# Two-layer transformer with mixed sequence branches and a routed mixture of experts

A Trainium2 kernel in raw Bass, and a series of changes to it. Each change is traced through the code, then its result is given.

The kernel runs two layers in `nc.Fori(0, DEPTH)`, with one block of five engine programs per layer, and ends with a final norm. In the expert part GpSimd scatters the normalised rows into `xslots`, and blocks of 80 rows are loaded alternately into XR[0] and XR[1]. PE transposes each block and applies the gate, up and down weights from a six-slot ring, while other engines evacuate PSUM and store results to `yslots`. Experts with more than 80 rows continue in overflow blocks, and GpSimd then gathers rows into YG[0] to YG[7], which the vector engine adds into X3. Semaphores order all of this: those made by `sem(...)` are cleared by the barrier after each layer, while `scattered` and `gathered` keep counting across layers.

## The inputs

The reference program's inputs, by name, type and shape:

~~~text
x: float32 [1, 512, 1024]
norm1_g: float32 [2, 1024]
w_in: float32 [2, 1024, 3072]
rwkv_mu: float32 [2, 1024]
rwkv_w0: float32 [2, 256]
rwkv_w2: float32 [2, 64, 256]
rwkv_a0: float32 [2, 256]
rwkv_a2: float32 [2, 64, 256]
rwkv_g2: float32 [2, 128, 256]
rwkv_kk: float32 [2, 256]
rwkv_ka: float32 [2, 256]
rwkv_rk: float32 [2, 4, 64]
rwkv_ln_g: float32 [2, 256]
rwkv_ln_b: float32 [2, 256]
sgu_ln_g: float32 [2, 256]
sgu_ln_b: float32 [2, 256]
sgu_w: float32 [2, 4, 128, 128]
sgu_b: float32 [2, 4, 128]
diff_lq1: float32 [2, 32]
diff_lk1: float32 [2, 32]
diff_lq2: float32 [2, 32]
diff_lk2: float32 [2, 32]
diff_subln_g: float32 [2, 64]
w_out: float32 [2, 1024, 1024]
norm2_g: float32 [2, 1024]
router_group_w: float32 [2, 1024, 4]
router_group_b: float32 [2, 4]
router_expert_w: float32 [2, 1024, 32]
router_expert_b: float32 [2, 32]
moe_w_gate: float32 [2, 32, 1024, 512]
moe_w_up: float32 [2, 32, 1024, 512]
moe_w_down: float32 [2, 32, 512, 1024]
final_g: float32 [1024]
~~~

## The kernel

This version passes the check below. Parts that the changes do not touch are left out, as marked.

~~~python
import math
from contextlib import ExitStack
import concourse.bass as bass
from concourse import mybir
import numpy as np
F32 = mybir.dt.float32
I32 = mybir.dt.int32
U8 = mybir.dt.uint8
ALU = mybir.AluOpType
ACT = mybir.ActivationFunctionType
AX = mybir.AxisListType
P = 128
SEQ, D, DEPTH = 512, 1024, 2
NT = SEQ // P
KD = D // P
HEADS, HD, GW = 4, 64, 256
NE, GROUPS, EPG, FF = 32, 4, 8, 512
KF = FF // P
CAP = 80
NOV = (2 * SEQ - NE) // CAP
ROWS = (NE + NOV) * CAP
NR = GROUPS + NE
BN = 512
NEG = -1.0e30
RMS_EPS, SUBLN_EPS, LN_EPS, RWKV_LN_EPS = 1e-6, 1e-5, 1e-5, 64e-5
LOG_DECAY = -math.exp(-0.5)
LEVELS = [1, 2, 4, 8, 16, 32, 64]
def layout(fields):
    at, out = 0, {}
    for name, n in fields:
        out[name] = (at, n)
        at += n
    return out, at
CF, NCF = layout([("ident", P), ("causal", P), ("unit", 4 * P), ("head", P), ("ones", P),
                  ("cosA", NT * 8), ("sinA", NT * 8), ("cosD", NT * 4), ("sinD", NT * 4),
                  ("down4", GROUPS), ("down8", EPG), ("slot0", NE), ("hop", NE), ("blocks", NOV)])
PC, NPC = layout([("g1", KD), ("mu", 8), ("w0", 2), ("a0", 2), ("kk", 2), ("ka", 2), ("rk", 2),
                  ("lng", 2), ("lnb", 2), ("sgub", HEADS)])
PR, NPR = layout([("sgug", GW), ("sgub", GW), ("subln", HD), ("lq1", 32), ("lk1", 32), ("lq2", 32),
                  ("lk2", 32), ("lam", 1), ("oml", 1), ("rb", NR)])
def build(nc, x, w_in, w_out, pcol, prow, w2a2, g2, sguT, router, norm2_g, w_gate, w_up, w_down,
          final_g, cf, cm, out):
    ctx, of_layer = ExitStack(), ExitStack()
    with ctx:
        def sb(name, n, dt=F32):
            return ctx.enter_context(nc.sbuf_tensor(name, [P, n], dt))
        def view(t, lo, n, pat=None, **kw):
            v = t[:, lo:lo + n]
            return v.rearrange(pat, **kw) if pat else v
        sems = []
        def sem(name):
            sems.append(of_layer.enter_context(nc.semaphore(name)))
            return sems[-1]
        X = sb("X", NT * D)
        XNTb = sb("XNT", KD * SEQ)
        RING = sb("RING", 6 * 4096)
        TOK = sb("TOK", 4 * 2048)
        XSb = sb("XS", 8 * SEQ)
        SC = sb("SCAN", 4096)
        CFs = sb("CF", NCF)
        CMs = sb("CM", 14 * P, U8)
        PCs = sb("PCOL", NPC)
        PRs = sb("PROW", NPR)
        OMU = sb("OMU", 8)
        OKA = sb("OKA", 2)
        RT = sb("ROUTER", KD * NR)
        SM = sb("SMALL", 300)
        IDX = sb("IDX", 8, I32)
        WT = sb("WT", 8)
        OVI = sb("OVI", NOV + 1, I32)
        PSALL = ctx.enter_context(nc.psum_tensor("banks", [P, 8 * BN], F32))
        PS = [PSALL[:, i * BN:(i + 1) * BN] for i in range(8)]
        def cst(name):
            lo, n = CF[name]
            return CFs[:, lo:lo + n]
        def pc(name, i):
            return PCs[:, PC[name][0] + i:PC[name][0] + i + 1]
        def pr(name):
            lo, n = PR[name]
            return PRs[:, lo:lo + n]
        X3 = X[:, :].rearrange("p (i d) -> p i d", i=NT)
        XNT = XNTb[:, :].rearrange("p (k t) -> p k t", k=KD)
        QKT = view(XNTb, 0, 2048, "p (j t) -> p j t", j=4)
        PB = view(XNTb, 2048, 2048, "p (b m t) -> p b m t", b=2, m=2)
        MT = view(XNTb, 0, 3072, "p (j t) -> p j t", j=6)
        SLOT = [RING[:, s * 4096:(s + 1) * 4096] for s in range(6)]
        SC0 = 3 * 4096
        XN = view(RING, SC0, 4096, "p (i d) -> p i d", i=NT)
        WORK = [view(RING, SC0 + 516 * i, 516) for i in range(7)]
        UB = view(RING, SC0, 4096, "p (u n) -> p u n", u=8)
        DB = view(RING, SC0 + 4096, 1024, "p (u n) -> p u n", u=8)
        EB = view(RING, SC0 + 5120, 1024, "p (u n) -> p u n", u=8)
        MB = view(RING, SC0 + 6144, 1024, "p (u n) -> p u n", u=8)
        TT = view(RING, SC0 + 7168, 1536, "p (w m n) -> p w m n", w=3, m=4)
        ZB = view(RING, SC0 + 8704, 128)
        SA = view(RING, SC0 + 8832, 128)
        ST = view(RING, SC0 + 8960, 128)
        PT = view(RING, SC0 + 9088, 1024, "p (b t) -> p b t", b=2)
        Y = view(RING, SC0 + 10112, 1024, "p (c t) -> p c t", c=2)
        W2A2 = view(RING, SC0 + 11136, 256)
        G2 = view(RING, SC0 + 11392, 256)
        SGT = view(RING, SC0 + 11648, 512, "p (h t) -> p h t", h=HEADS)
        TK = [view(TOK, b * 2048, 2048, "p (i n) -> p i n", i=NT) for b in range(4)]
        QKV = {"A": TK[0], "D": TK[2]}
        VAD, UV = TK[1], TK[3]
        XS = XSb[:, :].rearrange("p (g t) -> p g t", g=8)
        AR = view(SC, 0, 2048, "p (c m w t) -> p c m w t", c=2, m=4, w=2)
        BT = view(SC, 2048, 1024, "p (c t) -> p c t", c=2)
        KT = view(SC, 3072, 1024, "p (c t) -> p c t", c=2)
        G2ROW = view(SC, 0, D)
        XN2 = view(TOK, 0, 4096, "p (i d) -> p i d", i=NT)
        XR = [view(TOK, 4096 + b * 1024, 1024) for b in range(2)]
        XT = [view(TOK, 6144 + b * KD * CAP, KD * CAP, "p (k s) -> p k s", k=KD) for b in range(2)]
        HS = [view(XSb, b * 320, KF * CAP, "p (k s) -> p k s", k=KF) for b in range(2)]
        HT = [view(XSb, 640 + b * 320, KF * CAP, "p (k s) -> p k s", k=KF) for b in range(2)]
        YS = [view(XSb, 1280 + b * 1024, 1024) for b in range(2)]
        YG = [view(TOK, n * 1024, 1024) for n in range(8)]
        RW = view(XSb, 3328, 768)
        small_at = [0]
        def small(n):
            lo = small_at[0]
            small_at[0] += n
            assert small_at[0] <= 300
            return SM[:, lo:lo + n]
# ... lines 125 to 130 left out
        xslots = nc.dram_tensor("x_slots", (ROWS, D), F32).ap()
        yslots = nc.dram_tensor("y_slots", (ROWS, D), F32).ap()
        xs_e = xslots.rearrange("(e s) d -> e s d", s=CAP)
        ys_e = yslots.rearrange("(e s) d -> e s d", s=CAP)
        wg_v = w_gate.rearrange("l e (p k) f -> (l e) p (k f)", p=P)
        wu_v = w_up.rearrange("l e (p k) f -> (l e) p (k f)", p=P)
        wd_v = w_down.rearrange("l e (k p) d -> (l e) p k d", p=P)
        const_in = ctx.enter_context(nc.semaphore("const_in"))
        slots_zeroed = ctx.enter_context(nc.semaphore("slots_zeroed"))
        zero_tile = ctx.enter_context(nc.semaphore("zero_tile"))
        masks_made = ctx.enter_context(nc.semaphore("masks_made"))
        scattered = ctx.enter_context(nc.semaphore("scattered"))
        gathered = [ctx.enter_context(nc.semaphore(f"gathered{n}")) for n in range(8)]
        with nc.Block() as block:
            @block.sync
            def _(sp):
                sp.dma_start(X3, x.rearrange("b (i p) d -> p (b i) d", p=P)).then_inc(const_in, 16)
                sp.dma_start(CFs[:, :], cf).then_inc(const_in, 16)
                sp.dma_start(RING[:, 0:14 * P], cm).then_inc(const_in, 16)
                sp.wait_ge(const_in, 48)
            @block.vector
            def _(dve):
                dve.wait_ge(const_in, 48)
                nc.vector.tensor_copy(CMs[:, :], RING[:, 0:14 * P]).then_inc(masks_made, 1)
            @block.gpsimd
            def _(pool):
                nc.gpsimd.memset(XR[0], 0.0).then_inc(zero_tile, 1)
                pool.wait_ge(zero_tile, 1)
                for e in range(0, NE + NOV, 4):
                    pool.dma_start(xs_e[e:e + 4, :, :].rearrange("e s d -> s e d"),
                                   XR[0][0:CAP, None, :].to_broadcast([CAP, 4, D])).then_inc(slots_zeroed, 16)
                for e in range(NE, NE + NOV, 4):
                    pool.dma_start(ys_e[e:e + 4, :, :].rearrange("e s d -> s e d"),
                                   XR[0][0:CAP, None, :].to_broadcast([CAP, 4, D])).then_inc(slots_zeroed, 16)
                pool.wait_ge(slots_zeroed, 16 * ((NE + 2 * NOV) // 4))
        params_in = sem("params_in")
        g2row_in = sem("g2row_in")
        slot_full = [sem(f"slot_full{s}") for s in range(6)]
        prep_done = sem("prep_done")
        n1_squares, n1_scaled = sem("n1_squares"), sem("n1_scaled")
        n1_turned = sem("n1_turned")
        n1_copied_a, n1_copied_v = sem("n1_copied_a"), sem("n1_copied_v")
        proj_ps, xs_scaled, xs_mixed, proj_copied = sem("proj_ps"), sem("xs_scaled"), sem("xs_mixed"), sem("proj_copied")
        lora_in = sem("lora_in")
        vec, gp, root_in, root_out = sem("vec"), sem("gp"), sem("root_in"), sem("root_out")
        cs_ready, exps_ready, scan_in, kk_sq = sem("cs_ready"), sem("exps_ready"), sem("scan_in"), sem("kk_sq")
        gelu_done, sgu_v, sgu_ps, sgu_w = sem("gelu_done"), sem("sgu_v"), sem("sgu_ps"), sem("sgu_w")
        roped = {m: sem(f"roped{m}") for m in "AD"}
        mix = {}
        for m in "AD":
            mix[m] = {n: sem(f"{n}{m}") for n in (
                "qk_ps", "qk_copied", "scores", "maxed", "exped", "probs", "pt_ps", "pt_copied", "o_ps", "o_done",
                "eye", "prod_ps", "prod_masked", "turn_ps", "turned", "m1_ps", "m1_copied",
                "de_ps", "de_merged", "z_ps", "z_copied", "sa_ps", "sa_copied", "y_ps", "y_copied", "s_ps", "s_done",
                "fin_in", "fin_ps", "fin_sq", "y_done")}
        mixed_done, mt_ps, mt_a, mt_v = sem("mixed_done"), sem("mt_ps"), sem("mt_a"), sem("mt_v")
        res_ps, res_added = sem("res_ps"), sem("res_added")
        n2_squares, n2_scaled, n2_turned, n2_copied_a, n2_copied_v = (
            sem("n2_squares"), sem("n2_scaled"), sem("n2_turned"), sem("n2_copied_a"), sem("n2_copied_v"))
        logits, exp_in, exp_done, chosen, ranks, routed = sem("logits"), sem("exp_in"), sem("exp_done"), sem("chosen"), sem("ranks"), sem("routed")
        route_in = sem("route_in")
        xt_ps, xt_copied = sem("xt_ps"), sem("xt_copied")
        gate_ps, up_ps, gated, hidden = sem("gate_ps"), sem("up_ps"), sem("gated"), sem("hidden")
        y2_ps, y2_copied, y2_stored = sem("y2_ps"), sem("y2_copied"), [sem("y2_stored0"), sem("y2_stored1")]
        ov_go, ov_in, ov_turn, ov_turned, ov_gu, ov_silu, ov_hid, ov_y, ov_out, ov_st, ov_end = (
            sem(f"ov_{n}") for n in ("go", "in", "turn", "turned", "gu", "silu", "hid", "y", "out", "st", "end"))
        combined = sem("combined")
        rows_full, rows_sent = [sem("rows_full0"), sem("rows_full1")], sem("rows_sent")
        lam_in, sgu_done = sem("lam_in"), sem("sgu_done")
        RSTEPS = ["P", "T"] + [("L", n) for n in range(1, 7)] + [("C", m) for m in range(4)] + ["F"]
        USTEPS = 18
        def half_steps():
            r, u = 0, 0
            while r < len(RSTEPS) or u < USTEPS:
                if r < len(RSTEPS):
                    yield "rwkv", RSTEPS[r]
                    r += 1
                for _ in range(2 if r % 2 else 1):
                    if u < USTEPS:
                        yield "attn", u
                        u += 1
        HALVES = [(0, "A"), (1, "D")]
        PROJ = ([("b", g) for g in range(8)] + [("t", (0, i)) for i in range(NT)] + [("l", n) for n in range(6)]
                + [("t", (1, i)) for i in range(NT)] + [("n", c) for c in range(2)]
                + [("t", (b, i)) for b in range(2, 4) for i in range(NT)])
        def copied(*group):
            return PROJ.index(group) - 7
        BLOCK_USED = [4, 8] + [PROJ.index(("t", (b, NT - 1))) + 1 for b in range(4)]
        MT_OF = {0: 0, 1: 1, 4: 2, 5: 3, 6: 4, 7: 5}
        unit_of = [(i, h) for i in range(NT) for h in range(HEADS)]
        with nc.Fori(0, DEPTH) as layer:
            with nc.Block() as block:
                @block.sync
                def _(sp):
                    one = bass.ds(layer, 1)
                    for dst, src in ((PCs[:, :], pcol[one].rearrange("a p n -> p (a n)")),
                                     (PRs[:, :], prow[one, :].to_broadcast([P, NPR])),
                                     (W2A2, w2a2[one].rearrange("a p n -> p (a n)")),
                                     (G2, g2[one].rearrange("a p n -> p (a n)")),
                                     (SGT, sguT[one].rearrange("a p h t -> p (a h) t")),
                                     (RT[:, :], router[one].rearrange("a p n -> p (a n)"))):
                        sp.dma_start(dst, src).then_inc(params_in, 16)
                    for n in range(6):
                        if n >= 3:
                            sp.wait_ge(proj_ps, BLOCK_USED[n - 3])
                        sp.dma_start(SLOT[n % 3], w_in[one, n].rearrange("a p n -> p (a n)")).then_inc(slot_full[n % 3], 16)
                    for n in range(2):
                        sp.wait_ge(proj_ps, BLOCK_USED[n + 3])
                        sp.dma_start(SLOT[n], w_out[one, n].rearrange("a p n -> p (a n)")).then_inc(slot_full[n], 16)
                    def load(e, h, waits):
                        for m, v in enumerate((wg_v, wu_v, wd_v)):
                            s = (2 + 3 * h + m) % 6
                            sp.wait_ge(*waits[m])
                            src = v[bass.ds(layer * NE + e, 1)]
                            if m < 2:
                                sp.dma_start(SLOT[s], src.rearrange("a p n -> p (a n)")).then_inc(slot_full[s], 16)
                            else:
                                sp.dma_start(SLOT[s].rearrange("p (k d) -> p k d", k=KF),
                                             src.rearrange("a p k d -> p (a k) d")).then_inc(slot_full[s], 16)
                    load(0, 0, [(proj_ps, BLOCK_USED[5]), (mixed_done, 1), (mixed_done, 1)])
                    sp.dma_start(G2ROW, norm2_g[one, :].to_broadcast([P, D])).then_inc(g2row_in, 16)
                    load(1, 1, [(res_ps, 8), (res_ps, 8), (res_ps, 8)])
                    def load_rows(e, h):
                        sp.dma_start(XR[h][0:CAP, :], xs_e[bass.ds(e, 1)].rearrange("a s d -> s (a d)")).then_inc(rows_full[h], 16)
                    sp.wait_ge(rows_sent, 1)
                    load_rows(0, 0)
                    load_rows(1, 1)
                    with sp.Fori(1, NE // 2) as i:
                        for h in range(2):
                            e = 2 * i + h
                            sp.wait_ge(xt_ps, e - 1)
                            load_rows(e, h)
                            load(e, h, [(gate_ps, e - 1), (up_ps, e - 1), (y2_ps, e - 1)])
                    sp.wait_ge(xt_ps, NE - 1)
                    load_rows(NE, 0)
                    sp.wait_ge(routed, 1)
                    nov = sp.value_load(OVI[0:1, NOV:NOV + 1], min_val=0, max_val=NOV)
                    with sp.If(nov > 0):
                        with sp.Fori(0, nov) as j:
                            sp.wait_ge(ov_go, j + 1)
                            e = sp.value_load(OVI[0:1, bass.ds(j, 1)], min_val=0, max_val=NE - 1)
                            w = layer * NE + e
                            sp.dma_start(SLOT[0], wg_v[bass.ds(w, 1)].rearrange("a p n -> p (a n)")).then_inc(ov_in, 16)
                            sp.dma_start(SLOT[1], wu_v[bass.ds(w, 1)].rearrange("a p n -> p (a n)")).then_inc(ov_in, 16)
                            sp.dma_start(SLOT[2].rearrange("p (k d) -> p k d", k=KF),
                                         wd_v[bass.ds(w, 1)].rearrange("a p k d -> p (a k) d")).then_inc(ov_in, 16)
                            sp.dma_start(XR[1][0:CAP, :], xs_e[bass.ds(j + NE, 1)].rearrange("a s d -> s (a d)")).then_inc(ov_in, 16)
                            sp.wait_ge(ov_out, j + 1)
                            sp.dma_start(ys_e[bass.ds(j + NE, 1)].rearrange("a s d -> s (a d)"), YS[0][0:CAP, :]).then_inc(ov_st, 16)
                            sp.wait_ge(ov_st, 16 * (j + 1))
                            sp.sem_inc(ov_go, 1)
                    sp.sem_inc(ov_end, 1)
                @block.tensor
                def _(pe):
# ... lines 285 to 517 left out
                    M = RW[:, 0:NT * NE].rearrange("p (i e) -> p i e", i=NT)
# ... lines 519 to 527 left out
                    def turn_rows(src, done):
                        rows = src[0:CAP, :].rearrange("s (p k) -> s p k", k=KD)
                        for k in range(KD):
                            last = tr(PS[k // 4][:, (k % 4) * CAP:(k % 4 + 1) * CAP], rows[:, :, k], ident[0:CAP, 0:CAP])
                        last.then_inc(done, 1)
                    def gate_or_up(w, bank, xt):
                        w = w.rearrange("p (k n) -> p k n", k=KD)
                        for f in range(KF):
                            for k in range(KD):
                                last = mm(bank[:, f * CAP:(f + 1) * CAP], w[:, k, f * P:(f + 1) * P], xt[:, k, :], start=(k == 0), stop=(k == KD - 1))
                        return last
                    def down(w, ht):
                        w = w.rearrange("p (k d) -> p k d", k=KF)
                        for n in range(2):
                            for k in range(KF):
                                last = mm(PS[6 + n][0:CAP, :], ht[:, k, :], w[:, k, n * BN:(n + 1) * BN], start=(k == 0), stop=(k == KF - 1))
                        return last
                    pe.wait_ge(route_in, 1)
                    pe.wait_ge(rows_full[0], 16)
                    turn_rows(XR[0], xt_ps)
                    full0 = (3, 3, 2, 0, 0, 0)
                    with pe.Fori(0, NE // 2) as i:
                        for h in range(2):
                            e = 2 * i + h
                            sg, su, sd = [(2 + 3 * h + m) % 6 for m in range(3)]
                            pe.wait_ge(xt_copied, e + 1)
                            pe.wait_ge(slot_full[sg], 16 * (i + full0[sg] + 1))
                            pe.wait_ge(hidden, e + 1)
                            gate_or_up(SLOT[sg], PS[2 + h], XT[h]).then_inc(gate_ps, 1)
                            pe.wait_ge(slot_full[su], 16 * (i + full0[su] + 1))
                            gate_or_up(SLOT[su], PS[4 + h], XT[h]).then_inc(up_ps, 1)
                            if h == 0:
                                pe.wait_ge(rows_full[1], 16 * (i + 1))
                            else:
                                pe.wait_ge(rows_full[0], 16 * (i + 2))
                            turn_rows(XR[1 - h], xt_ps)
                            pe.wait_ge(hidden, e + 3)
                            pe.wait_ge(slot_full[sd], 16 * (i + full0[sd] + 1))
                            pe.wait_ge(y2_copied, e + 1)
                            down(SLOT[sd], HT[h]).then_inc(y2_ps, 1)
                    pe.wait_ge(xt_copied, NE + 1)
                    pe.wait_ge(y2_ps, NE)
                    pe.sem_inc(ov_go, 1)
                    nov = pe.value_load(OVI[0:1, NOV:NOV + 1], min_val=0, max_val=NOV)
                    with pe.If(nov > 0):
                        pe.wait_ge(y2_copied, NE + 1)
                        with pe.Fori(0, nov) as j:
                            pe.wait_ge(ov_in, 64 * (j + 1))
                            turn_rows(XR[1], ov_turn)
                            pe.wait_ge(ov_turned, j + 1)
                            gate_or_up(SLOT[0], PS[2], XT[1])
# ... lines 579 to 583 left out
                def _(act):
                    ac = nc.scalar.activation
                    roots = [0]
                    def root(t):
                        roots[0] += 1
                        act.wait_ge(root_in, roots[0])
                        ac(t, t, ACT.Sqrt).then_inc(root_out, 1)
# ... lines 591 to 707 left out
                    with act.Fori(0, NE // 2) as i:
                        for h in range(2):
# ... lines 710 to 715 left out
                            act.wait_ge(y2_copied, e + 2)
                            act.dma_start(ys_e[bass.ds(e, 1)].rearrange("a s d -> s (a d)"), YS[h][0:CAP, :]).then_inc(y2_stored[h], 16)
                    nov = act.value_load(OVI[0:1, NOV:NOV + 1], min_val=0, max_val=NOV)
                    for h in range(2):
# ... lines 720 to 728 left out
                def _(dve):
                    V = nc.vector
                    count, roots = [0], [0]
                    def link(ins):
                        count[0] += 1
                        ins.then_inc(vec, 1)
                        dve.wait_ge(vec, count[0])
                    def rstd(out, ss, scale, eps):
                        V.tensor_scalar(out, ss, scale, eps, ALU.mult, ALU.add).then_inc(root_in, 1)
                        roots[0] += 1
                        dve.wait_ge(root_out, roots[0])
                        link(V.reciprocal(out, out))
# ... lines 741 to 800 left out
                    link(V.tensor_tensor(UV[:, :, GW:], UV[:, :, GW:], pr("sgug")[:, None, :].to_broadcast([P, NT, GW]), ALU.mult))
                    V.tensor_tensor(UV[:, :, GW:], UV[:, :, GW:], pr("sgub")[:, None, :].to_broadcast([P, NT, GW]), ALU.add).then_inc(sgu_v, 1)
                    dve.wait_ge(lam_in, 2)
                    link(V.tensor_tensor(lamt[:, 2:3], lamt[:, 0:1], lamt[:, 1:2], ALU.subtract))
# ... lines 805 to 908 left out
                    for i in range(NT):
                        link(V.tensor_tensor(o[:, i], o[:, i], d3[:, i, :, None].to_broadcast([P, HEADS, HD]), ALU.mult))
                    for i in range(NT):
                        link(V.tensor_tensor(o[:, i], o[:, i], pr("subln")[:, None, :].to_broadcast([P, HEADS, HD]), ALU.mult))
                    dve.sem_inc(mixed_done, 1)
                    for j in range(1, 6, 2):
                        dve.wait_ge(mt_ps, j + 1)
# ... lines 916 to 931 left out
                    L = rv(0, NT * NR).rearrange("p (i n) -> p i n", i=NT)
                    link(V.tensor_tensor(L, PS[0][:, 0:NT * NR].rearrange("p (i n) -> p i n", i=NT),
                                         pr("rb")[:, None, :].to_broadcast([P, NT, NR]), ALU.add))
                    def first_max(vals, n, down, top, hot):
                        t3 = top[:, :, None]
                        wide = [P, NT, n]
                        link(V.tensor_reduce(top, vals, AX.X, ALU.max))
                        link(V.tensor_tensor(hot, vals, t3.to_broadcast(wide), ALU.is_equal))
                        link(V.tensor_tensor(hot, hot, down[:, None, :].to_broadcast(wide), ALU.mult))
                        link(V.tensor_reduce(rv(760, 4), hot, AX.X, ALU.max))
                        link(V.tensor_tensor(hot, hot, rv(760, 4)[:, :, None].to_broadcast(wide), ALU.is_equal))
                    gl = L[:, :, 0:GROUPS]
                    gtop, ghot = rv(144, 4), rv(148, 16).rearrange("p (i n) -> p i n", i=NT)
                    first_max(gl, GROUPS, cst("down4"), gtop, ghot)
                    gexp = rv(640, 16).rearrange("p (i n) -> p i n", i=NT)
                    V.tensor_tensor(gexp, gl, gtop[:, :, None].to_broadcast([P, NT, GROUPS]), ALU.subtract).then_inc(exp_in, 1)
                    pg = rv(164, 128).rearrange("p (i g e) -> p i g e", i=NT, g=GROUPS)
                    for i in range(NT):
                        link(V.tensor_tensor(pg[:, i], L[:, i, GROUPS:].rearrange("p (g e) -> p g e", g=GROUPS),
                                             ghot[:, i, :, None].to_broadcast([P, GROUPS, EPG]), ALU.mult))
                    el = rv(292, 32).rearrange("p (i e) -> p i e", i=NT)
                    link(V.tensor_reduce(el, rv(164, 128).rearrange("p (i g e) -> p i e g", i=NT, g=GROUPS), AX.X, ALU.add))
# ... lines 954 to 967 left out
                    for i in range(NT):
                        gh = ghot[:, i, :, None].to_broadcast([P, GROUPS, EPG])
                        link(V.tensor_tensor(O1[:, i], gh, h1[:, i, None, :].to_broadcast([P, GROUPS, EPG]), ALU.mult))
                        link(V.tensor_tensor(O2[:, i], gh, h2[:, i, None, :].to_broadcast([P, GROUPS, EPG]), ALU.mult))
                    V.tensor_tensor(rv(0, 128), rv(396, 128), rv(164, 128), ALU.add).then_inc(chosen, 1)
                    dve.wait_ge(ranks, 1)
# ... lines 974 to 981 left out
                    link(V.scalar_tensor_tensor(hop, hop, float(CAP), cst("hop"), ALU.mult, ALU.add))
                    cmp = XSb[:, 0:NOV * NE].rearrange("p (b e) -> p b e", b=NOV)
                    link(V.tensor_tensor(cmp, ends[:, None, :].to_broadcast([P, NOV, NE]),
                                         cst("blocks")[:, :, None].to_broadcast([P, NOV, NE]), ALU.is_le))
                    link(V.tensor_reduce(rv(620, NOV), cmp, AX.X, ALU.add))
                    link(V.tensor_copy(OVI[:, 0:NOV], rv(620, NOV)))
                    link(V.tensor_copy(OVI[:, NOV:NOV + 1], ends[:, NE - 1:NE]))
                    rk = PS[1][:, 0:NT * NE].rearrange("p (i e) -> p i e", i=NT)
                    sl = rv(0, 128).rearrange("p (i e) -> p i e", i=NT)
                    wide = [P, NT, NE]
                    link(V.tensor_scalar(sl, rk, CAP - 0.5, None, ALU.is_ge))
                    link(V.tensor_tensor(sl, sl, hop[:, None, :].to_broadcast(wide), ALU.mult))
                    link(V.tensor_tensor(sl, sl, rk, ALU.add))
                    link(V.tensor_tensor(sl, sl, cst("slot0")[:, None, :].to_broadcast(wide), ALU.add))
                    for j, o in enumerate((rv(396, 128), rv(164, 128))):
                        link(V.tensor_tensor(o, o, rv(0, 128), ALU.mult))
                        link(V.tensor_reduce(rv(144 + 4 * j, 4), o.rearrange("p (i e) -> p i e", i=NT), AX.X, ALU.add))
                        link(V.tensor_copy(IDX[:, 4 * j:4 * j + 4], rv(144 + 4 * j, 4)))
                    dve.sem_inc(route_in, 1)
                    dve.sem_inc(routed, 1)
                    dve.sem_inc(hidden, 2)
                    def copy_rows(xt):
                        return V.tensor_copy(xt.rearrange("p (t k) s -> p t (k s)", t=2),
                                             PSALL[:, 0:2 * BN].rearrange("p (t n) -> p t n", t=2)[:, :, 0:4 * CAP])
                    dve.wait_ge(xt_ps, 1)
                    copy_rows(XT[0]).then_inc(xt_copied, 1)
                    with dve.Fori(0, NE // 2) as i:
                        for h in range(2):
                            e = 2 * i + h
                            dve.wait_ge(xt_ps, e + 2)
                            copy_rows(XT[1 - h]).then_inc(xt_copied, 1)
                            dve.wait_ge(up_ps, e + 1)
                            dve.wait_ge(gated, e + 1)
                            V.tensor_tensor(HT[h].rearrange("p k s -> p (k s)"), HS[h].rearrange("p k s -> p (k s)"),
                                            PS[4 + h][:, 0:KF * CAP], ALU.mult).then_inc(hidden, 1)
                    nov = dve.value_load(OVI[0:1, NOV:NOV + 1], min_val=0, max_val=NOV)
                    with dve.If(nov > 0):
                        with dve.Fori(0, nov) as j:
                            dve.wait_ge(ov_turn, j + 1)
                            copy_rows(XT[1]).then_inc(ov_turned, 1)
                            dve.wait_ge(ov_silu, j + 1)
                            V.tensor_tensor(HT[0].rearrange("p k s -> p (k s)"), HS[0].rearrange("p k s -> p (k s)"),
                                            PS[4][:, 0:KF * CAP], ALU.mult).then_inc(ov_hid, 1)
                    for n in range(8):
                        i, j = divmod(n, 2)
                        dve.wait_ge(gathered[n], 16 * (layer + 1))
                        ins = V.scalar_tensor_tensor(X3[:, i, :], YG[n], WT[:, n:n + 1], X3[:, i, :], ALU.mult, ALU.add)
                        ins.then_inc(combined, 1)
                        dve.wait_ge(combined, n + 1)
                @block.gpsimd
                def _(pool):
                    G = nc.gpsimd
                    done = [0]
                    def link(ins):
                        done[0] += 1
                        ins.then_inc(gp, 1)
                        pool.wait_ge(gp, done[0])
                    for m, b, heads, half in (("A", 0, 8, 8), ("D", 2, 16, 4)):
                        pool.wait_ge(proj_copied, copied("t", (b, NT - 1)))
                        t = QKV[m].rearrange("p i (g n) -> p i g n", g=heads)
                        a1, a2 = t[:, :, :, 0:half], t[:, :, :, half:2 * half]
                        shp = [P, NT, heads, half]
                        cos, sin = (cst(f + m).rearrange("p (i n) -> p i n", i=NT)[:, :, None, :].to_broadcast(shp) for f in ("cos", "sin"))
                        w = [view(RING, SC0 + 10112 + q * 256, 256, "p (i g n) -> p i g n", i=NT, g=heads) for q in range(4)]
                        G.tensor_tensor(w[0], a1, cos, ALU.mult)
                        G.tensor_tensor(w[1], a2, sin, ALU.mult)
                        G.tensor_tensor(w[2], a2, cos, ALU.mult)
                        link(G.tensor_tensor(w[3], a1, sin, ALU.mult))
                        G.tensor_tensor(a1, w[0], w[1], ALU.subtract).then_inc(roped[m], 1)
                        G.tensor_tensor(a2, w[2], w[3], ALU.add).then_inc(roped[m], 1)
                        pool.wait_ge(roped[m], 2)
                    eye = cst("ident")[:, None, :].to_broadcast([P, 8, P])
                    for buf in (DB, EB):
                        G.tensor_copy(buf, eye).then_inc(mix["A"]["eye"], 1)
                    pool.wait_ge(mix["A"]["y_ps"], 4)
                    for buf in (DB, EB):
                        G.tensor_copy(buf, eye).then_inc(mix["D"]["eye"], 1)
                    pool.wait_ge(routed, 1)
                    pool.wait_ge(n2_scaled, 4)
                    for n in range(8):
                        i, j = n // 2, n % 2
                        pool.indirect_dma_start(xslots[:, :], bass.IndirectOffsetOnAxis(ap=IDX[:, 4 * j + i:4 * j + i + 1], axis=0),
                                                XN2[:, i, :], None).then_inc(scattered, 16)
                    pool.wait_ge(scattered, 128 * (layer + 1))
                    pool.sem_inc(rows_sent, 1)
                    for h in range(2):
                        pool.wait_ge(y2_stored[h], 16 * (NE // 2 + 1))
                    pool.wait_ge(xt_copied, NE + 1)
                    pool.wait_ge(ov_end, 1)
                    for n in range(8):
                        i, j = divmod(n, 2)
                        pool.indirect_dma_start(YG[n], None, yslots[:, :],
                                                bass.IndirectOffsetOnAxis(ap=IDX[:, 4 * j + i:4 * j + i + 1], axis=0)).then_inc(gathered[n], 16)
            lo, hi = min(s.num for s in sems), max(s.num for s in sems)
            nc.all_engine_barrier(sems_to_clear=range(lo, hi + 1))
        of_layer.close()
        fin_in, fin_sq, fin_vec, fin_done, fin_out = (ctx.enter_context(nc.semaphore(n)) for n in
                                                      ("fin_g", "fin_squares", "fin_vec", "fin_done", "fin_out"))
        OUTB = view(TOK, 0, 4096, "p (i d) -> p i d", i=NT)
        with nc.Block() as block:
            @block.sync
            def _(sp):
                sp.dma_start(G2ROW, final_g.rearrange("(a n) -> a n", a=1).to_broadcast([P, D])).then_inc(fin_in, 16)
                for i in range(NT):
                    sp.wait_ge(fin_done, i + 1)
                    sp.dma_start(out[0, i * P:(i + 1) * P, :], OUTB[:, i, :]).then_inc(fin_out, 16)
                sp.wait_ge(fin_out, 16 * NT)
            @block.scalar
            def _(act):
                for i in range(NT):
                    nc.scalar.activation(XNTb[:, i * D:(i + 1) * D], X3[:, i, :], ACT.Square, accum_out=ss1[:, i:i + 1]).then_inc(fin_sq, 1)
                act.wait_ge(fin_vec, 1)
                nc.scalar.activation(rs1, rs1, ACT.Sqrt).then_inc(fin_sq, 1)
            @block.vector
            def _(dve):
                dve.wait_ge(fin_sq, NT)
                nc.vector.tensor_scalar(rs1, ss1, 1.0 / D, RMS_EPS, ALU.mult, ALU.add).then_inc(fin_vec, 1)
                dve.wait_ge(fin_sq, NT + 1)
                nc.vector.reciprocal(rs1, rs1).then_inc(fin_vec, 1)
                dve.wait_ge(fin_vec, 2)
                dve.wait_ge(fin_in, 16)
                for i in range(NT):
                    nc.vector.scalar_tensor_tensor(OUTB[:, i, :], X3[:, i, :], rs1[:, i:i + 1], G2ROW, ALU.mult, ALU.mult).then_inc(fin_done, 1)
def constants():
    t = np.arange(P)
    cf = np.zeros((P, NCF), np.float32)
    def put(name, a):
        lo, n = CF[name]
        cf[:, lo:lo + n] = a
# ... lines 1111 to 1124 left out
    put("hop", (NE - 1 - np.arange(NE)) * CAP)
    put("blocks", np.arange(NOV))
    cm = np.zeros((P, 14 * P), np.float32)
    for n, b in enumerate(LEVELS):
# ... lines 1129 to 1133 left out
def kernel(x, norm1_g, w_in, rwkv_mu, rwkv_w0, rwkv_w2, rwkv_a0, rwkv_a2, rwkv_g2, rwkv_kk, rwkv_ka, rwkv_rk,
           rwkv_ln_g, rwkv_ln_b, sgu_ln_g, sgu_ln_b, sgu_w, sgu_b, diff_lq1, diff_lk1, diff_lq2, diff_lk2,
           diff_subln_g, w_out, norm2_g, router_group_w, router_group_b, router_expert_w, router_expert_b,
           moe_w_gate, moe_w_up, moe_w_down, final_g):
    import concourse.bacc as bacc
    from concourse.bass_utils import run_bass_kernel_spmd
    L = DEPTH
# ... lines 1141 to 1149 left out
    def slots(w, cols):
        parts = [np.asarray(w)[:, :, c].reshape(L, KD, P, len(c)).transpose(0, 2, 1, 3).reshape(L, P, -1) for c in cols]
        return np.ascontiguousarray(np.stack(parts, 1))
    def per_channel(a, n):
        return np.asarray(a).reshape(L, n, P).transpose(0, 2, 1)
# ... lines 1155 to 1174 left out
    args = [nc.dram_tensor(f"in_{k}", a.shape, mybir.dt.from_np(a.dtype), kind="ExternalInput").ap() for k, a in arrays.items()]
    out = nc.dram_tensor("out_dram", (1, SEQ, D), F32, kind="ExternalOutput").ap()
# ... lines 1177 to 1180 left out
~~~

## The check

Each version is built for the chip and then run in the instruction-level simulator with its race detector on. The run must end, and the outputs must be finite and agree with the reference within bounds. A version can fail by a data race (a PSUM bank conflict among them), a semaphore race, a deadlock, NaN or inf, wrong values, a read of memory that it has not written, or a refusal by the build. The simulator fills memory that was never written with NaN and refuses most reads of bytes that still belong to an earlier tile.

## Change 1, to the kernel above

~~~diff
--- before.py
+++ after.py
@@ -49,7 +49,7 @@
             return v.rearrange(pat, **kw) if pat else v
         sems = []
         def sem(name):
-            sems.append(of_layer.enter_context(nc.semaphore(name)))
+            sems.append(ctx.enter_context(nc.semaphore(name)))
             return sems[-1]
         X = sb("X", NT * D)
         XNTb = sb("XNT", KD * SEQ)
@@ -139,8 +139,6 @@
         slots_zeroed = ctx.enter_context(nc.semaphore("slots_zeroed"))
         zero_tile = ctx.enter_context(nc.semaphore("zero_tile"))
         masks_made = ctx.enter_context(nc.semaphore("masks_made"))
-        scattered = ctx.enter_context(nc.semaphore("scattered"))
-        gathered = [ctx.enter_context(nc.semaphore(f"gathered{n}")) for n in range(8)]
         with nc.Block() as block:
             @block.sync
             def _(sp):
@@ -189,13 +187,14 @@
             sem("n2_squares"), sem("n2_scaled"), sem("n2_turned"), sem("n2_copied_a"), sem("n2_copied_v"))
         logits, exp_in, exp_done, chosen, ranks, routed = sem("logits"), sem("exp_in"), sem("exp_done"), sem("chosen"), sem("ranks"), sem("routed")
         route_in = sem("route_in")
+        scattered = sem("scattered")
+        rows_full, rows_free = [sem("rows_full0"), sem("rows_full1")], sem("rows_free")
         xt_ps, xt_copied = sem("xt_ps"), sem("xt_copied")
         gate_ps, up_ps, gated, hidden = sem("gate_ps"), sem("up_ps"), sem("gated"), sem("hidden")
         y2_ps, y2_copied, y2_stored = sem("y2_ps"), sem("y2_copied"), [sem("y2_stored0"), sem("y2_stored1")]
         ov_go, ov_in, ov_turn, ov_turned, ov_gu, ov_silu, ov_hid, ov_y, ov_out, ov_st, ov_end = (
             sem(f"ov_{n}") for n in ("go", "in", "turn", "turned", "gu", "silu", "hid", "y", "out", "st", "end"))
-        combined = sem("combined")
-        rows_full, rows_sent = [sem("rows_full0"), sem("rows_full1")], sem("rows_sent")
+        gathered, combined = sem("gathered"), sem("combined")
         lam_in, sgu_done = sem("lam_in"), sem("sgu_done")
         RSTEPS = ["P", "T"] + [("L", n) for n in range(1, 7)] + [("C", m) for m in range(4)] + ["F"]
         USTEPS = 18
@@ -250,19 +249,10 @@
                     load(0, 0, [(proj_ps, BLOCK_USED[5]), (mixed_done, 1), (mixed_done, 1)])
                     sp.dma_start(G2ROW, norm2_g[one, :].to_broadcast([P, D])).then_inc(g2row_in, 16)
                     load(1, 1, [(res_ps, 8), (res_ps, 8), (res_ps, 8)])
-                    def load_rows(e, h):
-                        sp.dma_start(XR[h][0:CAP, :], xs_e[bass.ds(e, 1)].rearrange("a s d -> s (a d)")).then_inc(rows_full[h], 16)
-                    sp.wait_ge(rows_sent, 1)
-                    load_rows(0, 0)
-                    load_rows(1, 1)
                     with sp.Fori(1, NE // 2) as i:
                         for h in range(2):
                             e = 2 * i + h
-                            sp.wait_ge(xt_ps, e - 1)
-                            load_rows(e, h)
                             load(e, h, [(gate_ps, e - 1), (up_ps, e - 1), (y2_ps, e - 1)])
-                    sp.wait_ge(xt_ps, NE - 1)
-                    load_rows(NE, 0)
                     sp.wait_ge(routed, 1)
                     nov = sp.value_load(OVI[0:1, NOV:NOV + 1], min_val=0, max_val=NOV)
                     with sp.If(nov > 0):
@@ -1024,7 +1014,7 @@
                                             PS[4][:, 0:KF * CAP], ALU.mult).then_inc(ov_hid, 1)
                     for n in range(8):
                         i, j = divmod(n, 2)
-                        dve.wait_ge(gathered[n], 16 * (layer + 1))
+                        dve.wait_ge(gathered, 16 * (n + 1))
                         ins = V.scalar_tensor_tensor(X3[:, i, :], YG[n], WT[:, n:n + 1], X3[:, i, :], ALU.mult, ALU.add)
                         ins.then_inc(combined, 1)
                         dve.wait_ge(combined, n + 1)
@@ -1062,8 +1052,16 @@
                         i, j = n // 2, n % 2
                         pool.indirect_dma_start(xslots[:, :], bass.IndirectOffsetOnAxis(ap=IDX[:, 4 * j + i:4 * j + i + 1], axis=0),
                                                 XN2[:, i, :], None).then_inc(scattered, 16)
-                    pool.wait_ge(scattered, 128 * (layer + 1))
-                    pool.sem_inc(rows_sent, 1)
+                    pool.wait_ge(scattered, 128)
+                    for b in range(2):
+                        pool.dma_start(XR[b][0:CAP, :], xs_e[b, :, :]).then_inc(rows_full[b], 16)
+                    with pool.Fori(1, NE // 2) as i:
+                        for h in range(2):
+                            e = 2 * i + h
+                            pool.wait_ge(xt_ps, e - 1)
+                            pool.dma_start(XR[h][0:CAP, :], xs_e[bass.ds(e, 1)].rearrange("a s d -> s (a d)")).then_inc(rows_full[h], 16)
+                    pool.wait_ge(xt_ps, NE - 1)
+                    pool.dma_start(XR[0][0:CAP, :], xs_e[NE, :, :]).then_inc(rows_full[0], 16)
                     for h in range(2):
                         pool.wait_ge(y2_stored[h], 16 * (NE // 2 + 1))
                     pool.wait_ge(xt_copied, NE + 1)
@@ -1071,10 +1069,9 @@
                     for n in range(8):
                         i, j = divmod(n, 2)
                         pool.indirect_dma_start(YG[n], None, yslots[:, :],
-                                                bass.IndirectOffsetOnAxis(ap=IDX[:, 4 * j + i:4 * j + i + 1], axis=0)).then_inc(gathered[n], 16)
+                                                bass.IndirectOffsetOnAxis(ap=IDX[:, 4 * j + i:4 * j + i + 1], axis=0)).then_inc(gathered, 16)
             lo, hi = min(s.num for s in sems), max(s.num for s in sems)
             nc.all_engine_barrier(sems_to_clear=range(lo, hi + 1))
-        of_layer.close()
         fin_in, fin_sq, fin_vec, fin_done, fin_out = (ctx.enter_context(nc.semaphore(n)) for n in
                                                       ("fin_g", "fin_squares", "fin_vec", "fin_done", "fin_out"))
         OUTB = view(TOK, 0, 4096, "p (i d) -> p i d", i=NT)
~~~

The XR row loads move to the GpSimd queue, scattered and one shared gathered join the semaphores cleared after each layer, and all of these are held in ctx. Two things are to be checked: whether gathered reaching 16 * (n + 1) proves that YG[n] has landed, and whether the layer-end barrier may clear scattered, rows_full and gathered, which GpSimd DMAs increment.

GpSimd issues eight gathers in a row with no wait between them, and each ends in `.then_inc(gathered, 16)`, 128 in all. The vector engine reads YG[0] after `dve.wait_ge(gathered, 16 * (n + 1))` at 16. The Trainium skill's page "DMA: Bandwidth & Descriptors" says that each of the 16 engines posts its own +1 when its share has landed, and that the engines finish independently. Eight engines done with gathers 0 and 1 already give 16, while the other eight still owe their parts of YG[0]. Increments of any of the eight gathers can satisfy the wait, so 16 does not prove that YG[0] has landed. This is a semaphore race.

The barrier now clears scattered and gathered as well as rows_full, and GpSimd DMAs increment all three. The software descriptor generator keeps its own total per semaphore, which a plain clear leaves alone, and a GpSimd drain waits for that total. In the second layer scattered would reach 128 against 256. That is a second fault, but it needs the second layer's drain; the wait on gathered is met in the first layer.

Verdict: it fails with a semaphore race.

Result: the version failed with a semaphore race.

~~~text
SemaphoreRace: DVE (I-3719) waits for semaphore $242 gathered >= 16, which can be met by Pool (I-3829) (incremented it to 16) and also by Pool (I-3850) (incremented it to 128): on hardware the wait may pass after either.
~~~

## Change 2, to the kernel above

~~~diff
--- before.py
+++ after.py
@@ -141,6 +141,8 @@
         masks_made = ctx.enter_context(nc.semaphore("masks_made"))
         scattered = ctx.enter_context(nc.semaphore("scattered"))
         gathered = [ctx.enter_context(nc.semaphore(f"gathered{n}")) for n in range(8)]
+        rows_full = [ctx.enter_context(nc.semaphore(f"rows_full{h}")) for h in range(2)]
+        LOADS = [NE // 2 + 1, NE // 2]
         with nc.Block() as block:
             @block.sync
             def _(sp):
@@ -195,7 +197,6 @@
         ov_go, ov_in, ov_turn, ov_turned, ov_gu, ov_silu, ov_hid, ov_y, ov_out, ov_st, ov_end = (
             sem(f"ov_{n}") for n in ("go", "in", "turn", "turned", "gu", "silu", "hid", "y", "out", "st", "end"))
         combined = sem("combined")
-        rows_full, rows_sent = [sem("rows_full0"), sem("rows_full1")], sem("rows_sent")
         lam_in, sgu_done = sem("lam_in"), sem("sgu_done")
         RSTEPS = ["P", "T"] + [("L", n) for n in range(1, 7)] + [("C", m) for m in range(4)] + ["F"]
         USTEPS = 18
@@ -250,19 +251,10 @@
                     load(0, 0, [(proj_ps, BLOCK_USED[5]), (mixed_done, 1), (mixed_done, 1)])
                     sp.dma_start(G2ROW, norm2_g[one, :].to_broadcast([P, D])).then_inc(g2row_in, 16)
                     load(1, 1, [(res_ps, 8), (res_ps, 8), (res_ps, 8)])
-                    def load_rows(e, h):
-                        sp.dma_start(XR[h][0:CAP, :], xs_e[bass.ds(e, 1)].rearrange("a s d -> s (a d)")).then_inc(rows_full[h], 16)
-                    sp.wait_ge(rows_sent, 1)
-                    load_rows(0, 0)
-                    load_rows(1, 1)
                     with sp.Fori(1, NE // 2) as i:
                         for h in range(2):
                             e = 2 * i + h
-                            sp.wait_ge(xt_ps, e - 1)
-                            load_rows(e, h)
                             load(e, h, [(gate_ps, e - 1), (up_ps, e - 1), (y2_ps, e - 1)])
-                    sp.wait_ge(xt_ps, NE - 1)
-                    load_rows(NE, 0)
                     sp.wait_ge(routed, 1)
                     nov = sp.value_load(OVI[0:1, NOV:NOV + 1], min_val=0, max_val=NOV)
                     with sp.If(nov > 0):
@@ -543,7 +535,7 @@
                                 last = mm(PS[6 + n][0:CAP, :], ht[:, k, :], w[:, k, n * BN:(n + 1) * BN], start=(k == 0), stop=(k == KF - 1))
                         return last
                     pe.wait_ge(route_in, 1)
-                    pe.wait_ge(rows_full[0], 16)
+                    pe.wait_ge(rows_full[0], 16 * (LOADS[0] * layer + 1))
                     turn_rows(XR[0], xt_ps)
                     full0 = (3, 3, 2, 0, 0, 0)
                     with pe.Fori(0, NE // 2) as i:
@@ -1063,7 +1055,15 @@
                         pool.indirect_dma_start(xslots[:, :], bass.IndirectOffsetOnAxis(ap=IDX[:, 4 * j + i:4 * j + i + 1], axis=0),
                                                 XN2[:, i, :], None).then_inc(scattered, 16)
                     pool.wait_ge(scattered, 128 * (layer + 1))
-                    pool.sem_inc(rows_sent, 1)
+                    for b in range(2):
+                        pool.dma_start(XR[b][0:CAP, :], xs_e[b, :, :]).then_inc(rows_full[b], 16)
+                    with pool.Fori(1, NE // 2) as i:
+                        for h in range(2):
+                            e = 2 * i + h
+                            pool.wait_ge(xt_ps, e - 1)
+                            pool.dma_start(XR[h][0:CAP, :], xs_e[bass.ds(e, 1)].rearrange("a s d -> s (a d)")).then_inc(rows_full[h], 16)
+                    pool.wait_ge(xt_ps, NE - 1)
+                    pool.dma_start(XR[0][0:CAP, :], xs_e[NE, :, :]).then_inc(rows_full[0], 16)
                     for h in range(2):
                         pool.wait_ge(y2_stored[h], 16 * (NE // 2 + 1))
                     pool.wait_ge(xt_copied, NE + 1)
~~~

The XR row loads move from the sync queue to the GpSimd queue, rows_full becomes a semaphore that lives across layers, and the first PE wait on it counts layers through LOADS. Two things are to be checked: whether each XR[h] is reloaded only after turn_rows has read it, and whether every rows_full wait in the PE loop requires the current layer's load.

xt_ps rises once per `turn_rows` of a row block: first for block 0, then for block e + 1 in trip e. The load of block e overwrites block e - 2, whose transposes are increment e - 1, and GpSimd first runs `pool.wait_ge(xt_ps, e - 1)`. Block 32 replaces block 30 after `pool.wait_ge(xt_ps, NE - 1)`, which is 31. The increment sits on the last transpose and xt_ps is cleared per layer, so the reloads are ordered.

rows_full now lies outside `sems` and is never cleared. XR[0] takes blocks 0, 2, ..., 32, which is 17 loads and 272; XR[1] takes 16 loads and 256. In the second layer the first PE wait asks 16 * 18 = 288, which needs the new block 0. At i = 0, h = 0, `pe.wait_ge(rows_full[1], 16 * (i + 1))` asks for 16 and finds at least 256.

`turn_rows(XR[1 - h], xt_ps)` then reads XR[1] with no order against the load that brings the count to 272, a data race. The wait `16 * (i + 2)` is stale too, but comes later, at h = 1.

Verdict: it fails with a data race.

Result: the version failed with a data race.

~~~text
RaceCondition: Single-core race (core 0)
READ(TOK) without proper synchronization with prior op WRITE(TOK) that updates rows_full1 to 272, but this READ only waited on rows_full1 >= 256. The prior op is SDMA packets on SWDGE queue 0 (qPoolDynamic) engines 0,1,2,3,4,5,6,7,8,9,10,11,12,13,14,15 (#72 on engine 0).
Prior Instruction I-3809 :  PL DMACopy out=[dt.float32@TOK_set+5120:[[8192, 80], [1, 1024]]] in=[dt.float32@x_slots_set+81920:[[1024, 80], [1, 1024]]] queue=qPoolDynamic mode=Copy oob_is_err=True cce_op=AluOpType.bypass single_packet=False ant_dge_precooked=False  update:S[rows_full1]+=16
[cut]
~~~

## Change 3, to the kernel above

~~~diff
--- before.py
+++ after.py
@@ -139,8 +139,6 @@
         slots_zeroed = ctx.enter_context(nc.semaphore("slots_zeroed"))
         zero_tile = ctx.enter_context(nc.semaphore("zero_tile"))
         masks_made = ctx.enter_context(nc.semaphore("masks_made"))
-        scattered = ctx.enter_context(nc.semaphore("scattered"))
-        gathered = [ctx.enter_context(nc.semaphore(f"gathered{n}")) for n in range(8)]
         with nc.Block() as block:
             @block.sync
             def _(sp):
@@ -189,13 +187,14 @@
             sem("n2_squares"), sem("n2_scaled"), sem("n2_turned"), sem("n2_copied_a"), sem("n2_copied_v"))
         logits, exp_in, exp_done, chosen, ranks, routed = sem("logits"), sem("exp_in"), sem("exp_done"), sem("chosen"), sem("ranks"), sem("routed")
         route_in = sem("route_in")
+        scattered = sem("scattered")
+        rows_full, rows_free = [sem("rows_full0"), sem("rows_full1")], sem("rows_free")
         xt_ps, xt_copied = sem("xt_ps"), sem("xt_copied")
         gate_ps, up_ps, gated, hidden = sem("gate_ps"), sem("up_ps"), sem("gated"), sem("hidden")
         y2_ps, y2_copied, y2_stored = sem("y2_ps"), sem("y2_copied"), [sem("y2_stored0"), sem("y2_stored1")]
         ov_go, ov_in, ov_turn, ov_turned, ov_gu, ov_silu, ov_hid, ov_y, ov_out, ov_st, ov_end = (
             sem(f"ov_{n}") for n in ("go", "in", "turn", "turned", "gu", "silu", "hid", "y", "out", "st", "end"))
-        combined = sem("combined")
-        rows_full, rows_sent = [sem("rows_full0"), sem("rows_full1")], sem("rows_sent")
+        gathered, combined = [sem(f"gathered{n}") for n in range(8)], sem("combined")
         lam_in, sgu_done = sem("lam_in"), sem("sgu_done")
         RSTEPS = ["P", "T"] + [("L", n) for n in range(1, 7)] + [("C", m) for m in range(4)] + ["F"]
         USTEPS = 18
@@ -250,19 +249,10 @@
                     load(0, 0, [(proj_ps, BLOCK_USED[5]), (mixed_done, 1), (mixed_done, 1)])
                     sp.dma_start(G2ROW, norm2_g[one, :].to_broadcast([P, D])).then_inc(g2row_in, 16)
                     load(1, 1, [(res_ps, 8), (res_ps, 8), (res_ps, 8)])
-                    def load_rows(e, h):
-                        sp.dma_start(XR[h][0:CAP, :], xs_e[bass.ds(e, 1)].rearrange("a s d -> s (a d)")).then_inc(rows_full[h], 16)
-                    sp.wait_ge(rows_sent, 1)
-                    load_rows(0, 0)
-                    load_rows(1, 1)
                     with sp.Fori(1, NE // 2) as i:
                         for h in range(2):
                             e = 2 * i + h
-                            sp.wait_ge(xt_ps, e - 1)
-                            load_rows(e, h)
                             load(e, h, [(gate_ps, e - 1), (up_ps, e - 1), (y2_ps, e - 1)])
-                    sp.wait_ge(xt_ps, NE - 1)
-                    load_rows(NE, 0)
                     sp.wait_ge(routed, 1)
                     nov = sp.value_load(OVI[0:1, NOV:NOV + 1], min_val=0, max_val=NOV)
                     with sp.If(nov > 0):
@@ -1024,7 +1014,7 @@
                                             PS[4][:, 0:KF * CAP], ALU.mult).then_inc(ov_hid, 1)
                     for n in range(8):
                         i, j = divmod(n, 2)
-                        dve.wait_ge(gathered[n], 16 * (layer + 1))
+                        dve.wait_ge(gathered[n], 16)
                         ins = V.scalar_tensor_tensor(X3[:, i, :], YG[n], WT[:, n:n + 1], X3[:, i, :], ALU.mult, ALU.add)
                         ins.then_inc(combined, 1)
                         dve.wait_ge(combined, n + 1)
@@ -1062,8 +1052,16 @@
                         i, j = n // 2, n % 2
                         pool.indirect_dma_start(xslots[:, :], bass.IndirectOffsetOnAxis(ap=IDX[:, 4 * j + i:4 * j + i + 1], axis=0),
                                                 XN2[:, i, :], None).then_inc(scattered, 16)
-                    pool.wait_ge(scattered, 128 * (layer + 1))
-                    pool.sem_inc(rows_sent, 1)
+                    pool.wait_ge(scattered, 128)
+                    for b in range(2):
+                        pool.dma_start(XR[b][0:CAP, :], xs_e[b, :, :]).then_inc(rows_full[b], 16)
+                    with pool.Fori(1, NE // 2) as i:
+                        for h in range(2):
+                            e = 2 * i + h
+                            pool.wait_ge(xt_ps, e - 1)
+                            pool.dma_start(XR[h][0:CAP, :], xs_e[bass.ds(e, 1)].rearrange("a s d -> s (a d)")).then_inc(rows_full[h], 16)
+                    pool.wait_ge(xt_ps, NE - 1)
+                    pool.dma_start(XR[0][0:CAP, :], xs_e[NE, :, :]).then_inc(rows_full[0], 16)
                     for h in range(2):
                         pool.wait_ge(y2_stored[h], 16 * (NE // 2 + 1))
                     pool.wait_ge(xt_copied, NE + 1)
~~~

The XR row loads move to the GpSimd queue, and scattered and the eight gathered semaphores join the set cleared after each layer, with waits that no longer depend on layer. Two things are to be checked: whether the layer-end barrier may clear scattered, rows_full and gathered, which GpSimd DMAs increment, and whether each XR[h] is reloaded only after turn_rows has read it.

`scattered = sem("scattered")`, rows_full and gathered are now in `sems`, so `nc.all_engine_barrier(sems_to_clear=range(lo, hi + 1))` clears them after each layer. Their increments come from GpSimd DMAs: eight scatters give 128, the row loads give 272 and 256, and each gather gives 16. The waits of 128, `16 * (i + 2)` and 16 fit a count that starts from zero. However, the software descriptor generator keeps its own running total for each semaphore, a plain clear does not reset it, and a GpSimd drain waits until the semaphore reaches it.

At the end of the first layer the total for scattered is 128 and the semaphore is 128. The clear takes the semaphore to 0 and leaves the total. The second layer's scatters bring them to 256 and 128. No further DMA raises scattered, so the drain that closes the second layer waits for ever; gathered, at 16 against 32, is short likewise.

The reload of XR[h] is ordered: block e waits for xt_ps at e - 1, the turn of block e - 2. The clear alone breaks the kernel.

Verdict: it fails with a semaphore race.

Result: the version failed with a semaphore race.

~~~text
SemaphoreRace: Pool (I-3864) drains, which waits for semaphore $217 scattered to reach 256, the software DGE's count for the DMAs it queued on it, but the semaphore is at 128 after being decremented or cleared without a dma_reset: on hardware Pool is still waiting (dma_reset the semaphore before clearing it).
~~~

## Change 4, to the kernel above

~~~diff
--- before.py
+++ after.py
@@ -141,6 +141,8 @@
         masks_made = ctx.enter_context(nc.semaphore("masks_made"))
         scattered = ctx.enter_context(nc.semaphore("scattered"))
         gathered = [ctx.enter_context(nc.semaphore(f"gathered{n}")) for n in range(8)]
+        rows_full = [ctx.enter_context(nc.semaphore(f"rows_full{h}")) for h in range(2)]
+        LOADS = [NE // 2 + 1, NE // 2]
         with nc.Block() as block:
             @block.sync
             def _(sp):
@@ -195,7 +197,6 @@
         ov_go, ov_in, ov_turn, ov_turned, ov_gu, ov_silu, ov_hid, ov_y, ov_out, ov_st, ov_end = (
             sem(f"ov_{n}") for n in ("go", "in", "turn", "turned", "gu", "silu", "hid", "y", "out", "st", "end"))
         combined = sem("combined")
-        rows_full, rows_sent = [sem("rows_full0"), sem("rows_full1")], sem("rows_sent")
         lam_in, sgu_done = sem("lam_in"), sem("sgu_done")
         RSTEPS = ["P", "T"] + [("L", n) for n in range(1, 7)] + [("C", m) for m in range(4)] + ["F"]
         USTEPS = 18
@@ -250,19 +251,10 @@
                     load(0, 0, [(proj_ps, BLOCK_USED[5]), (mixed_done, 1), (mixed_done, 1)])
                     sp.dma_start(G2ROW, norm2_g[one, :].to_broadcast([P, D])).then_inc(g2row_in, 16)
                     load(1, 1, [(res_ps, 8), (res_ps, 8), (res_ps, 8)])
-                    def load_rows(e, h):
-                        sp.dma_start(XR[h][0:CAP, :], xs_e[bass.ds(e, 1)].rearrange("a s d -> s (a d)")).then_inc(rows_full[h], 16)
-                    sp.wait_ge(rows_sent, 1)
-                    load_rows(0, 0)
-                    load_rows(1, 1)
                     with sp.Fori(1, NE // 2) as i:
                         for h in range(2):
                             e = 2 * i + h
-                            sp.wait_ge(xt_ps, e - 1)
-                            load_rows(e, h)
                             load(e, h, [(gate_ps, e - 1), (up_ps, e - 1), (y2_ps, e - 1)])
-                    sp.wait_ge(xt_ps, NE - 1)
-                    load_rows(NE, 0)
                     sp.wait_ge(routed, 1)
                     nov = sp.value_load(OVI[0:1, NOV:NOV + 1], min_val=0, max_val=NOV)
                     with sp.If(nov > 0):
@@ -543,7 +535,7 @@
                                 last = mm(PS[6 + n][0:CAP, :], ht[:, k, :], w[:, k, n * BN:(n + 1) * BN], start=(k == 0), stop=(k == KF - 1))
                         return last
                     pe.wait_ge(route_in, 1)
-                    pe.wait_ge(rows_full[0], 16)
+                    pe.wait_ge(rows_full[0], 16 * (LOADS[0] * layer + 1))
                     turn_rows(XR[0], xt_ps)
                     full0 = (3, 3, 2, 0, 0, 0)
                     with pe.Fori(0, NE // 2) as i:
@@ -557,9 +549,9 @@
                             pe.wait_ge(slot_full[su], 16 * (i + full0[su] + 1))
                             gate_or_up(SLOT[su], PS[4 + h], XT[h]).then_inc(up_ps, 1)
                             if h == 0:
-                                pe.wait_ge(rows_full[1], 16 * (i + 1))
+                                pe.wait_ge(rows_full[1], 16 * (LOADS[1] * layer + i + 1))
                             else:
-                                pe.wait_ge(rows_full[0], 16 * (i + 2))
+                                pe.wait_ge(rows_full[0], 16 * (LOADS[0] * layer + i + 2))
                             turn_rows(XR[1 - h], xt_ps)
                             pe.wait_ge(hidden, e + 3)
                             pe.wait_ge(slot_full[sd], 16 * (i + full0[sd] + 1))
@@ -1063,7 +1055,15 @@
                         pool.indirect_dma_start(xslots[:, :], bass.IndirectOffsetOnAxis(ap=IDX[:, 4 * j + i:4 * j + i + 1], axis=0),
                                                 XN2[:, i, :], None).then_inc(scattered, 16)
                     pool.wait_ge(scattered, 128 * (layer + 1))
-                    pool.sem_inc(rows_sent, 1)
+                    for b in range(2):
+                        pool.dma_start(XR[b][0:CAP, :], xs_e[b, :, :]).then_inc(rows_full[b], 16)
+                    with pool.Fori(1, NE // 2) as i:
+                        for h in range(2):
+                            e = 2 * i + h
+                            pool.wait_ge(xt_ps, e - 1)
+                            pool.dma_start(XR[h][0:CAP, :], xs_e[bass.ds(e, 1)].rearrange("a s d -> s (a d)")).then_inc(rows_full[h], 16)
+                    pool.wait_ge(xt_ps, NE - 1)
+                    pool.dma_start(XR[0][0:CAP, :], xs_e[NE, :, :]).then_inc(rows_full[0], 16)
                     for h in range(2):
                         pool.wait_ge(y2_stored[h], 16 * (NE // 2 + 1))
                     pool.wait_ge(xt_copied, NE + 1)
~~~

The XR row loads move to the GpSimd queue, rows_full lives across layers outside the cleared set, and all three PE waits on it add LOADS times layer. Two things are to be checked: whether LOADS equals the number of loads that each rows_full[h] counts per layer, and whether each load into XR[h] follows both the scatter and the last turn_rows that read that buffer.

XR[0] receives blocks 0, then 2 to 30 in the loop, then `xs_e[NE, :, :]`: 1 + 15 + 1 = 17 loads. XR[1] receives blocks 1, 3, ..., 31, which is 16. `LOADS = [NE // 2 + 1, NE // 2]` is [17, 16]. rows_full is made with ctx before the first `sem(...)`, so no barrier clears it. At h = 0 PE turns block 2i + 1, load i + 1 of XR[1], and waits for 16 * (16 * layer + i + 1). At h = 1 it turns block 2i + 2, load i + 2 of XR[0], and waits for 16 * (17 * layer + i + 2). The entry wait asks for load 1. Each threshold needs exactly the current layer's load.

Eight scatters add 128 per layer, and `pool.wait_ge(scattered, 128 * (layer + 1))` stands before the first load, so the rows have landed. Block e waits for xt_ps at e - 1, the increment on the last transpose of block e - 2 in that buffer; block 32 waits for 31. One load per rows_full[h] is thus in flight at a time, and the layer barrier separates the layers. The sync engine's overflow loads of XR[1] no longer follow rows_sent, but they wait for ov_go, which PE first raises after xt_copied reaches NE + 1.

Verdict: it passes the check.

Result: the version passed the check.

## Change 5, to the kernel above

~~~diff
--- before.py
+++ after.py
@@ -159,10 +159,7 @@
                 for e in range(0, NE + NOV, 4):
                     pool.dma_start(xs_e[e:e + 4, :, :].rearrange("e s d -> s e d"),
                                    XR[0][0:CAP, None, :].to_broadcast([CAP, 4, D])).then_inc(slots_zeroed, 16)
-                for e in range(NE, NE + NOV, 4):
-                    pool.dma_start(ys_e[e:e + 4, :, :].rearrange("e s d -> s e d"),
-                                   XR[0][0:CAP, None, :].to_broadcast([CAP, 4, D])).then_inc(slots_zeroed, 16)
-                pool.wait_ge(slots_zeroed, 16 * ((NE + 2 * NOV) // 4))
+                pool.wait_ge(slots_zeroed, 16 * ((NE + NOV) // 4))
         params_in = sem("params_in")
         g2row_in = sem("g2row_in")
         slot_full = [sem(f"slot_full{s}") for s in range(6)]
~~~

The setup block no longer writes zeros to the overflow blocks of yslots, and its wait on slots_zeroed is lowered to 16 * ((NE + NOV) // 4). Two things are to be checked: whether the new slots_zeroed threshold equals the total that the remaining DMAs add, and whether the gathers into YG[n] read only rows of yslots that have been written.

NOV is (1024 - 32) // 80 = 12, so the remaining loop `for e in range(0, NE + NOV, 4):` runs 11 times and adds 176 to slots_zeroed. The new wait is 16 * (44 // 4) = 176. It needs every remaining DMA, so all 44 blocks of xslots are zeroed and XR[0] is no longer being read when the block ends.

In each layer the scalar engine stores `YS[h][0:CAP, :]` to `ys_e` for all 32 experts, which covers rows 0 to 2559. A rank of 80 or more adds `hop`, which leads to an overflow block. OVI[b] counts the entries of `ends` that are at most b, so the blocks that any expert owns are those below `ends[:, NE - 1:NE]`, the value copied to OVI[NOV] and read as nov. The sync engine loops over exactly nov blocks and stores 80 rows of each to `ys_e[bass.ds(j + NE, 1)]`.

Each of those trips waits for `ov_st` at 16 * (j + 1) before ov_end is raised. The gathers wait for ov_end, so the overflow rows they read are written in the same layer, and the zeros served no reader.

Verdict: it passes the check.

Result: the version passed the check.
